# A change to a kernel

A Trainium2 kernel in Tile. Each change is traced through the code before it is run; then its result is given, and at the end why.

## The inputs

From the reference program:

~~~python
D_MODEL = 1024
BATCH = 1
SEQ = 256
DEPTH = 1
GRID_W = 64
CTX_LEN = 256
RET_HEADS = 8
RET_QK_DIM = 128
RET_V_DIM = 256
RET_QK = RET_HEADS * RET_QK_DIM
RET_V = RET_HEADS * RET_V_DIM
RET_CHUNK = 128
ROPE_BASE = 10000.0
CONV_DIM = D_MODEL
CONV_WIDTH = 31
N_BRANCHES = 2
N_GROUPS = 4
EXPERTS_PER_GROUP = 8
N_EXPERTS = N_GROUPS * EXPERTS_PER_GROUP
EXPERT_TOP_K = 2
EXPERT_FF = 512
LN_EPS = 1e-5
ALPHA = (2.0 * DEPTH) ** 0.25
BETA = (8.0 * DEPTH) ** -0.25
Q_OFF = 0
K_OFF = Q_OFF + RET_QK
V_OFF = K_OFF + RET_QK
G_OFF = V_OFF + RET_V
GLU_OFF = G_OFF + RET_V
GATE_OFF = GLU_OFF + 2 * CONV_DIM
IN_COLS = GATE_OFF + N_BRANCHES * D_MODEL
kernel_name = 'hybrid_retention_conformer_hmoe_block'
~~~

The reference program's inputs, by name, type and shape:

~~~text
x: float32 [1, 256, 1024]
c: float32 [1, 1024]
ctx: float32 [1, 256, 1024]
c_ctx: float32 [1024]
w_ada: float32 [1, 1024, 6144]
b_ada: float32 [1, 6144]
w_in: float32 [1, 1024, 10240]
b_in: float32 [1, 10240]
ret_decay_fwd: float32 [1, 8]
ret_decay_bwd: float32 [1, 8]
w_ret_out: float32 [1, 2048, 1024]
conv_dw: float32 [1, 31, 1024]
conv_dw_b: float32 [1, 1024]
conv_ln_g: float32 [1, 1024]
conv_ln_b: float32 [1, 1024]
w_conv_out: float32 [1, 1024, 1024]
b_conv_out: float32 [1, 1024]
w_mix_out: float32 [1, 1024, 1024]
b_mix_out: float32 [1, 1024]
ln1_g: float32 [1, 1024]
ln1_b: float32 [1, 1024]
w_router_grp: float32 [1, 1024, 4]
b_router_grp: float32 [1, 4]
w_router_exp: float32 [1, 1024, 32]
b_router_exp: float32 [1, 32]
w_exp_gate: float32 [1, 32, 1024, 512]
w_exp_up: float32 [1, 32, 1024, 512]
w_exp_down: float32 [1, 32, 512, 1024]
ln2_g: float32 [1, 1024]
ln2_b: float32 [1, 1024]
~~~

## The kernel

This version passes the check below. Parts that the changes do not touch are left out, as marked.

~~~python
import numpy as np
from contextlib import ExitStack
import concourse.bass as bass
import concourse.tile as tile
from concourse import mybir
from concourse._compat import with_exitstack
F32 = mybir.dt.float32
BF16 = mybir.dt.bfloat16
F32R = mybir.dt.float32r
I32 = mybir.dt.int32
AF = mybir.ActivationFunctionType
ALU = mybir.AluOpType
AX = mybir.AxisListType
PSUM = bass.MemoryType.PSUM
D = 1024
NT = 256
P = 128
K_OFF, V_OFF, G_OFF, GLU_OFF, GATE_OFF = 1024, 2048, 4096, 6144, 8192
TAPS = 31
PAD = 15
NE = 32
CAP = 64
# ... lines 23 to 38 left out
BUFS = {"W8": 4, "Q8": 3, "X8": 4, "Y8": 6, "U8": 4, "T1": 5, "b2": 2}
@with_exitstack
def tile_block(ctx, tc, a, out):
    nc = tc.nc
    V, S, G, T = nc.vector, nc.scalar, nc.gpsimd, nc.tensor
    sb = ctx.enter_context(tc.tile_pool(name="sb", bufs=1))
# ... lines 45 to 50 left out
    def big(tag, shape, name, dt=F32):
        return sb.tile(shape, dt, tag=tag, name=name, bufs=BUFS[tag])
    def row1(name, shape=(P, NT)):
        return sb.tile(list(shape), F32, tag="T1", name=name, bufs=BUFS["T1"])
    def small(shape, name, dt=F32):
        return sb.tile([P] + list(shape), dt, name=name)
# ... lines 57 to 60 left out
    def load(dst, src):
        nc.sync.dma_start(dst, src)
# ... lines 63 to 65 left out
        nc.sync.dma_start(dst, bass.AP(tensor=src.tensor, offset=src.offset, ap=[[0, P], [1, n]]))
    def bc(ap, shape):
        return ap.to_broadcast([P] + list(shape))
# ... lines 69 to 72 left out
    def load_rows(w, r0, c0, name, tag="W8"):
# ... lines 74 to 77 left out
        T.matmul(ps, st[0], mv[0], start=start, stop=False)
        T.matmul(ps, st[0], mv[1], start=False, stop=False)
        T.matmul(ps, st[1], mv[0], start=False, stop=stop)
    def keep_clock(n):
        ps = misc(f"clk{len(clk)}")
        clk.append(ps)
        for _ in range(n):
            T.matmul(ps[:, 0:P], ident, onef, start=True, stop=True)
    clk = []
    def proj_t(ps, wq, act, nk=8):
# ... lines 88 to 90 left out
    def rstd_ops(dst, var, ve, t, scale=1.0):
# ... lines 92 to 94 left out
        for _ in range(3):
# ... lines 96 to 111 left out
        V.tensor_scalar(ve, var, EPS, None, op0=ALU.add)
# ... lines 113 to 117 left out
        V.scalar_tensor_tensor(dst, t, 1.5, dst, op0=ALU.add, op1=ALU.mult)
# ... lines 119 to 121 left out
    class Slice:
        def __init__(self, src, name):
            self.src, self.name, self.q = src, name, None
        def emit(self):
            if self.q is not None:
                return
            src = self.src()
# ... lines 129 to 133 left out
    def lazy(fn, *args):
        box = []
        def get():
            if not box:
                box.append(fn(*args))
            return box[0]
# ... lines 140 to 143 left out
        for _ in range(min(n, len(conv_ops))):
# ... lines 145 to 171 left out
    ident = sb.tile([P, P], F32, name="ident")
    G.iota(ident, pattern=[[1, P]], base=0, channel_multiplier=-1, allow_small_or_imprecise_dtypes=True)
    tri = sb.tile([P, P], BF16, name="tri")
    V.tensor_scalar(tri, ident, 0.0, None, op0=ALU.is_gt)
    V.tensor_scalar(ident, ident, 0.0, None, op0=ALU.is_equal)
    V.scalar_tensor_tensor(tri, ident, float(BIG), tri, op0=ALU.mult, op1=ALU.add)
# ... lines 178 to 180 left out
    V.tensor_scalar(oner, ident, 0.0, 1.0, op0=ALU.mult, op1=ALU.add)
    onef = oner.bitcast(F32)
    zero = sb.tile([1, P], F32R, name="zero")
    V.tensor_scalar(zero, onef[0:1], 0.0, None, op0=ALU.mult)
    slot = sb.tile([P, CAP], F32, name="slot")
    G.iota(slot, pattern=[[1, CAP]], base=BIG, channel_multiplier=0, allow_small_or_imprecise_dtypes=True)
    before = sb.tile([P, 8, 8], F32, name="before")
    G.iota(before, pattern=[[-1, 8], [1, 8]], base=0, channel_multiplier=0, allow_small_or_imprecise_dtypes=True)
    V.tensor_scalar(before, before, 0.0, None, op0=ALU.is_gt)
    enum = sb.tile([P, NE], F32, name="enum")
    G.iota(enum, pattern=[[1, NE]], base=0, channel_multiplier=0, allow_small_or_imprecise_dtypes=True)
    zp = sb.tile([P, 8, NT + 2 * PAD], F32, tag="zp", name="zp", bufs=1)
# ... lines 193 to 198 left out
    for i, nm in enumerate(("ret_decay_fwd", "ret_decay_bwd")):
# ... lines 200 to 202 left out
        S.activation(l1, l1, AF.Exp, scale=-1.0)
        V.tensor_scalar(l2, l1, 1.0, None, op0=ALU.add)
# ... lines 205 to 210 left out
        V.scalar_tensor_tensor(lg, lgx, 0.0, l1, op0=ALU.min, op1=ALU.subtract)
# ... lines 212 to 220 left out
        ps = misc("pps")
# ... lines 222 to 228 left out
        for i, nm in enumerate(("conv_dw_b", "conv_ln_g", "conv_ln_b", "b_conv_out")):
# ... lines 230 to 266 left out
        ps, w = adas[cb], adas["w", cb, r]
# ... lines 268 to 273 left out
    def ada_mod(cb):
        row = adas["r", cb]
        pt = misc(f"adt{cb}", (P, 4, P))
# ... lines 277 to 288 left out
        ps = misc("pps2")
# ... lines 290 to 296 left out
        ps = misc("pbs")
        T.transpose(ps[:, 0:80], brow, ident[:80, :80])
        V.tensor_copy(bcol, ps[:, 0:80])
        ps = misc("pts", (P, 8, 32))
# ... lines 301 to 322 left out
    def conv_pair(c0):
# ... lines 324 to 328 left out
        def tap_(j, ct):
            dst = ac[ct] if j else zp[:, ct, 0:NT]
# ... lines 331 to 339 left out
    def load_glu(hb, r):
        t = big("W8", [P, 4, 512], f"wz{hb}_{r}")
        for h in range(2):
            c0 = GLU_OFF + D * h + 256 * hb
# ... lines 344 to 347 left out
    def glu(hb):
        ws = gws[hb] = [lazy(load_glu, hb, r) for r in range(2)]
        box = {}
        def mm(kq, q, between=None):
# ... lines 352 to 355 left out
            for i in range(2):
                for h in range(2):
                    if between and (i, h) in between:
                        between[(i, h)]()
                    cs = slice(256 * h + P * i, 256 * h + P * i + P)
# ... lines 361 to 389 left out
        for _ in range(n):
# ... lines 391 to 437 left out
    rope = sb.tile([P, 2, NT], F32, tag="rope", name="rope", bufs=1)
# ... lines 439 to 447 left out
    def rope_out(dst, ps, bcl, name):
        t = row1(name)
        S.activation(dst, ps, AF.Identity, bias=bcol[:, bcl:bcl + 1])
        S.activation(t[0:64], ps[64:128], AF.Identity, bias=bcol[64:128, bcl:bcl + 1])
        S.activation(t[64:128], ps[0:64], AF.Identity, bias=bcol[0:64, bcl:bcl + 1])
        V.tensor_mul(dst, dst, rope[:, 0])
        V.tensor_mul(t, t, rope[:, 1])
        V.tensor_add(dst, dst, t)
    def proj_k(h):
# ... lines 457 to 460 left out
        def mm(q):
            if hh == 0:
                qks[p] = big("X8", [P, 2, 3, NT], f"qk{p}")
# ... lines 464 to 466 left out
        def post():
            rope_out(qks[p][:, hh, 0], box["ps"][:, 0], 8 + h, f"rk{h}")
            S.activation(qks[p][:, hh, 1], box["ps"][:, 1], AF.Identity, bias=bcol[:, 8 + h:9 + h])
# ... lines 470 to 485 left out
    def proj_n(c0, acts, emit, name, ntap):
        ws = [lazy(load_rows, w_in, 512 * r, c0, f"{name}w{r}") for r in range(2)]
        box = {}
        def mm(kq, wq):
            if kq == 0:
                i = 2 * (len(nbias) % 2)
                nbias.append(name)
                box["b"] = slab[:, i:i + 2].rearrange("p i n -> p (i n)")
                bcast(box["b"], a["b_in"][0, c0:c0 + 512], 512)
                box["ps"] = [acc(f"{name}p{i}") for i in range(len(acts))]
            for i, (act, t0) in enumerate(acts):
                for kk in range(2):
                    k = 2 * kq + kk
                    mm3(box["ps"][i], (act[0][:, k, t0:t0 + P], act[1][:, k, t0:t0 + P]),
                        (wq[0][:, kk, :], wq[1][:, kk, :]), k == 0, k == 7)
# ... lines 501 to 503 left out
        for kq in range(4):
            step(lambda q, kq=kq: mm(kq, q), post if kq == 3 else None,
                 Slice(lambda kq=kq: ws[kq // 2]()[:, 2 * (kq % 2):2 * (kq % 2) + 2, :], f"{name}q{kq}"), ntap)
            yield
    def proj_v(p):
        def emit(i, ps, b):
            if i == 0:
                vs[p] = big("X8", [P, 4, 512], f"v{p}")
            V.tensor_add(vs[p][:, i], ps, b)
        return proj_n(V_OFF + 512 * p, [(ulat, 0), (ulat, P), (uctx, 0), (uctx, P)], emit, f"v{p}", NTAP[3])
    def proj_g(p):
        def emit(i, ps, b):
            if i == 0:
                srs[p] = big("Y8", [P, 2, 2, 512], f"sr{p}")
            V.tensor_add(srs[p][:, 0, i], ps, b)
            S.activation(srs[p][:, 0, i], srs[p][:, 0, i], AF.Silu)
        return proj_n(G_OFF + 512 * p, [(ulat, 0), (ulat, P)], emit, f"g{p}", NTAP[4])
    def decay_a(p):
        for h in (2 * p, 2 * p + 1):
            dp = dps[h] = big("Y8", [P, 2, 4, NT], f"dp{h}")
            S.activation(dp[:, 0, 0:2], dist[:, 0], AF.Exp, scale=lg[:, h:h + 1])
            S.activation(dp[:, 1, 0:2], dist[:, 1], AF.Exp, scale=lg[:, 8 + h:9 + h])
    def decay_b(p):
        for h in (2 * p, 2 * p + 1):
            dp = dps[h]
            S.activation(dp[:, 0, 2:4], dist[:, 2], AF.Exp, scale=lg[:, h:h + 1])
            S.activation(dp[:, 1, 2:4], dist[:, 3], AF.Exp, scale=lg[:, 8 + h:9 + h])
        for h in (2 * p, 2 * p + 1):
# ... lines 532 to 534 left out
            for t in range(2):
                G.tensor_add(dp[:, 0, t, t * P:(t + 1) * P], dp[:, 0, t, t * P:(t + 1) * P], ident)
    def decay(pos_, p):
        return call(pos_, step, lambda _: decay_a(p)) + call(pos_ + 1, step, lambda _: decay_b(p))
    def scores(h):
# ... lines 540 to 547 left out
        def post():
            dp = dps[h]
            for s in range(2):
                V.scalar_tensor_tensor(dp[:, 1, 2 * s:2 * s + 2], box[s], KSCALE, dp[:, 0, 2 * s:2 * s + 2],
                                       op0=ALU.mult, op1=ALU.mult)
        step(mm, post)
    def retain(p):
# ... lines 555 to 564 left out
        def post():
            st = sb.tile([P, 4, 6], F32, tag="st", name=f"st{p}", bufs=2)
            mv = sb.tile([P, 4, 2], F32, tag="mv", name=f"mv{p}", bufs=2)
            rs = sb.tile([P, 4], F32, tag="rs", name=f"rs{p}", bufs=2)
# ... lines 569 to 573 left out
            def fill(i):
                if more:
                    more.pop(0)()
                elif i >= 2 and i % 3 != 1:
# ... lines 578 to 583 left out
            while more:
                fill(0)
            box["n"] = mv, rs
        def post2():
            sr, (mv, rs) = srs[p], box["n"]
            for i in range(4):
                hh, t = divmod(i, 2)
                o = sr[:, 1, t, hh * NT:(hh + 1) * NT]
                V.tensor_scalar(o, box[hh][:, t], mv[:, i, 0:1], rs[:, i:i + 1], op0=ALU.subtract, op1=ALU.mult)
# ... lines 593 to 600 left out
    last = []
    def ret_t(p, c2):
        box = {}
        def mm(_):
            if c2 == 0:
                rTs[p] = big("Y8", [P, 2, 4, NT], f"rT{p}", F32R)
            ps = box["ps"] = misc(f"rt{p}_{c2}", (P, 2, NT))
            for cc in range(2):
                for t in range(2):
                    T.transpose(ps[:, cc, t * P:(t + 1) * P],
                                srs[p][:, 1, t, (2 * c2 + cc) * P:(2 * c2 + cc + 1) * P], ident)
        def post():
            rT, ps = rTs[p], box["ps"]
            S.activation(rT[:, 0, 2 * c2:2 * c2 + 2], ps, AF.Copy)
            V.tensor_sub(rT[:, 1, 2 * c2:2 * c2 + 2], ps, rT[:, 0, 2 * c2:2 * c2 + 2].bitcast(F32))
        step(mm, post)
    def ret_out(p):
        ws = [lazy(load_rows, a["w_ret_out"][0], 512 * p, 512 * ch, f"wro{p}_{ch}") for ch in range(2)]
        for i in range(4):
            ch, c2 = divmod(i, 2)
# ... lines 621 to 629 left out
                    V.tensor_copy(yaT[:, 2 * i:2 * i + 2], box["ps"])
                else:
                    V.tensor_add(yaT[:, 2 * i:2 * i + 2], yaT[:, 2 * i:2 * i + 2], box["ps"])
            step(mm, post, Slice(lambda ch=ch, c2=c2: ws[ch]()[:, :, 256 * c2:256 * c2 + 256], f"qro{p}_{i}"), NTAP[5])
            yield
    arow = dr.tile([8, 512], F32, name="arow")
    def ada_rest(cb):
        box = {}
        def b2(name, dt=F32, n=P):
            return sb.tile([n, 512], dt, tag="b2", name=f"{name}{cb}", bufs=2)
        def mul_r(r):
            w = box["w"] = load_rows(w_ada, 512 * r, 512 * cb, f"wa{cb}_{r}", "X8")
            if r == 0:
                box["ac"], box["bb"] = b2("aac"), b2("bad", n=1)
                gload(box["bb"], a["b_ada"][:, 512 * cb:512 * cb + 512])
            G.tensor_mul(w, w, bc(pcol[:, 4 * r:4 * r + 4, None], (4, 512)))
# ... lines 646 to 652 left out
        def split():
            ac = box["w"][:, 0]
            box["q"] = hi, lo = b2("ahi", F32R), b2("alo", F32R)
            S.activation(hi, ac, AF.Copy)
            G.tensor_sub(lo, ac, hi.bitcast(F32))
        def total():
# ... lines 659 to 661 left out
            S.activation(box["w"][0:1, 1], ps[0:1], AF.Copy)
# ... lines 663 to 665 left out
    def side_plan():
        rest = [ada_rest(cb) for cb in range(4, 12)]
        ops = [None] * SIDE0 + [None] * (8 * SIDE)
        for i, r in enumerate(rest):
            for j, fn in enumerate(r):
                if fn is not None:
                    n = SIDE0 + SIDE * i + j
                    while len(ops) <= n:
                        ops.append(None)
# ... lines 675 to 677 left out
    def arow_bcast(dst, sec):
        bcast(dst, arow[sec - 4:sec - 2].rearrange("r c -> (r c)"), D)
    nbox = {}
    def conv_mean(_):
        while conv_ops:
            conv_ops.pop(0)()
        mu = misc("cmu")[:, 0:NT]
        T.matmul(mu, onef, csum, start=True, stop=True)
        V.scalar_tensor_tensor(zc, mu[:, None, :].to_broadcast([P, 8, NT]), -1.0 / D, zc,
                               op0=ALU.mult, op1=ALU.add)
    def conv_sq(_):
        sq = nbox["sq"] = big("Y8", [P, 8, NT], "sq")
        S.activation(sq, zc, AF.Square)
# ... lines 691 to 695 left out
    def conv_rstd():
        crs, ve, t = row1("crs"), row1("crsv"), row1("crst")
        nbox["rs"] = crs
        def newton():
            for _ in range(3):
                G.tensor_mul(t, crs, crs)
                G.tensor_mul(t, t, ve)
                G.tensor_scalar(t, t, -0.5, 1.5, op0=ALU.mult, op1=ALU.add)
                G.tensor_mul(crs, crs, t)
        return rstd_ops(crs, nbox["var"], ve, t, 1.0 / D)[0:2] + [newton]
    def conv_norm(E, k0):
        return lambda _: E.tensor_mul(zc[:, k0:k0 + 4], zc[:, k0:k0 + 4],
                                      nbox["rs"][:, None, :].to_broadcast([P, 4, NT]))
    def conv_act(ct):
        def go(_):
            if ct == 0:
                nbox["z"] = (big("U8", [P, 8, NT], "zh", F32R), big("U8", [P, 8, NT], "zl", F32R))
            zT = nbox["z"]
            z = row1(f"zs{ct}")
            S.activation(z, zc[:, ct], AF.Silu, scale=pcol[:, 40 + ct:41 + ct], bias=pcol[:, 48 + ct:49 + ct])
            S.activation(zT[0][:, ct], z, AF.Copy)
# ... lines 717 to 720 left out
    def gate(i, ct):
        hb = ct // 2
        if (i, hb) not in gw_:
            gw_[i, hb] = lazy(load_cols, w_in, GATE_OFF + D * i + 256 * hb, f"wg{i}_{hb}")
        cs = slice((ct % 2) * P, (ct % 2) * P + P)
# ... lines 726 to 729 left out
        def post():
            if ct % 4 == 0 and i == 0:
                if ct:
                    y_split(ct - 1)
                sg_[ct // 4] = big("X8", [P, 2, 4, NT], f"sg{ct}")
            S.activation(sg_[ct // 4][:, i, ct % 4], box["ps"][:, 0:NT], AF.Sigmoid,
                         bias=bcol[:, 64 + 8 * i + ct:65 + 8 * i + ct])
        step(mm, post, Slice(lambda: gw_[i, hb]()[:, :, cs], f"qg{i}_{ct}"))
    def conv_out(ct):
# ... lines 739 to 741 left out
        cs = slice((ct % 2) * P, (ct % 2) * P + P)
# ... lines 743 to 746 left out
        def post():
            if ct == 0:
                ybox["y"] = (big("X8", [P, 8, NT], "yh", F32R), big("X8", [P, 8, NT], "yl", F32R))
            sa, y = sg_[ct // 4][:, 0, ct % 4], sg_[ct // 4][:, 1, ct % 4]
            V.scalar_tensor_tensor(y, box["ps"][:, 0:NT], pcol[:, 56 + ct:57 + ct], y, op0=ALU.add, op1=ALU.mult)
# ... lines 752 to 754 left out
        step(mm, post, Slice(lambda: gw_["c", hb]()[:, :, cs], f"qco{ct}"))
    def y_split(ct):
        y = sg_[ct // 4][:, 1, ct % 4]
        S.activation(ybox["y"][0][:, ct], y, AF.Copy)
# ... lines 759 to 764 left out
    def cols(dst, src):
        load(dst.rearrange("p (r k) -> p r k", r=2), src.rearrange("(r p k) -> p r k", r=2, k=4))
    def arow_flat(sec):
        return arow[sec - 4:sec - 2].rearrange("r c -> (r c)")
    def rows_load(_):
        arow_bcast(tmp[:, 1], 4)
        bcast(tmp[:, 0], a["b_mix_out"][0], D)
        arow_bcast(gtf, 10)
    def rows_load2(_):
        for q in range(2):
            ln1[q] = row1(f"ln1_{q}")
            G.memset(ln1[q], 0.0)
            for i, nm in enumerate(("ln1_g", "ln1_b")):
                gload(ln1[q][64 * i:64 * i + 33:32], a[nm].rearrange("o (c q f) -> q (o c) f", c=2, q=2)[q])
# ... lines 779 to 783 left out
    def rows_use(_):
        for t in range(2):
            V.scalar_tensor_tensor(xr[:, t], xr[:, t], ALPHA, tmp[:, 0], op0=ALU.mult, op1=ALU.add)
        G.tensor_scalar(cf[:, 0], cf[:, 0], 1.0, 1.0, op0=ALU.mult, op1=ALU.add)
# ... lines 788 to 792 left out
    gtf = sb.tile([P, D], F32, name="gtf")
    xr = big("Y8", [P, 2, D], "xr")
    tmp = big("Y8", [P, 2, D], "tmp")
    ln1 = {}
    def weave(main, *sides):
        at = {}
        for side in sides:
            for pos_, fn in side:
                at.setdefault(pos_, []).append(fn)
        n = 0
        for g in main:
            for _ in g:
                n += 1
                for fn in at.pop(n, []):
# ... lines 807 to 823 left out
    body = ["X8"] + ["W8"] * 3 + ["Q8", "W8"] + ["Q8"] * 2 + ["X8"] * 2
    first = ["S8", "X8"] + ["Y8"] * 4 + ["zp", "U8"] + body + ["Y8"]
    cyc = ["S8", "X8"] + ["Y8"] * 3 + body[1:] + ["Y8"]
    slots = first + ["S8", "X8"] + ["Y8"] * 4 + ["U8"] + body[1:] + ["Y8"]
    while len(slots) < NCYC:
        slots += ["S8", "X8"] + ["Y8"] * 4 + body[1:] + ["Y8"]
    while len(slots) < 6 * NE - 24:
        slots += cyc
    while len(slots) < 6 * NE:
        slots += ["S8", "X8"] + body + ["Y8"]
    wts = {}
    plan = []
    for e0 in range(0, NE, 2):
        for e in (e0, e0 + 1):
            for nm in ("gate", "up"):
                plan += [(e, nm, r) for r in range(2)]
        if e0 == 0:
            plan = [(0, "gate", 1), (0, "up", 1), (1, "gate", 1), (1, "up", 1),
# ... lines 842 to 863 stand in the diff
    step(distances2)
    weave([one(proj_k, 1), one(proj_q, 0), one(proj_q, 1), proj_v(0), proj_g(0)], decay(4, 0))
    for p in range(3):
        h = 2 * p
        weave([one(proj_k, h + 2), one(proj_k, h + 3), one(proj_q, h + 2), one(proj_q, h + 3),
               proj_v(p + 1), proj_g(p + 1), ret_out(p)],
              call(1, scores, h), call(2, scores, h + 1), call(4, retain_all, p),
# ... lines 871 to 874 left out
    weave([one(gate, 0, 0), one(gate, 0, 1), one(gate, 1, 0), one(gate, 1, 1),
           one(gate, 0, 2), one(gate, 0, 3), one(gate, 1, 2), one(gate, 1, 3), ret_out(3)],
          call(1, scores, 6), call(2, scores, 7), call(4, lambda: last.append(retain(3))), call(QPOS, step, lambda _: last[0]()),
# ... lines 878 to 891 left out
    for ct in range(4, 8):
        conv_out(ct)
        if ct == NL[9]:
            step(lambda _: load(xr, a["x"][0].rearrange("(t p) d -> p t d", p=P)))
# ... lines 896 to 899 left out
    def mix_q(cb, kq, box):
        def mm(q):
# ... lines 902 to 908 left out
            for n, t in order:
                for kk in range(2):
                    k = 2 * n + kk
                    mm3(box["ps"][t], (yT[0][:, k, t * P:(t + 1) * P], yT[1][:, k, t * P:(t + 1) * P]),
                        (box[n][0][:, kk, :], box[n][1][:, kk, :]), k == 0, k == 7)
        def post():
            if kq == 3:
                cs = slice(512 * cb, 512 * cb + 512)
                r_ = [sb.tile([P, 512], F32, tag="b2", name=f"r{cb}_{t}", bufs=2) for t in range(2)]
                for t in range(2):
                    V.tensor_mul(r_[t], box["ps"][t], tmp[:, 1, cs])
                    V.tensor_add(xr[:, t, cs], xr[:, t, cs], r_[t])
                    V.bn_stats(st1[:, t, cb], xr[:, t, cs])
# ... lines 922 to 925 left out
    wr = sb.tile([P, 8, 36], F32, tag="wr", name="wr", bufs=1)
    rb = small((36,), "rb")
    def router_load(_):
        wrg = row1("wrg", (P, 2, 16))
        gload(wrg, a["w_router_grp"][0].rearrange("(r p k) e -> p r (k e)", p=P, r=2))
        wre = row1("wre", (P, 2, 128))
# ... lines 932 to 934 left out
        for o, n, nm in ((0, 4, "b_router_grp"), (4, 32, "b_router_exp")):
            gload(rb[:, o:o + n], bass.AP(tensor=a[nm].tensor, offset=a[nm].offset, ap=[[0, P], [1, n]]))
    def router_fold(_):
        wf = tmp[:, 0, 0:288].rearrange("p (k e) -> p k e", k=8)
        G.tensor_mul(wf, wr, bc(fsh[:, :, None], (8, 36)))
        G.tensor_mul(wr, wr, bc(fsc[:, :, None], (8, 36)))
        V.tensor_reduce(wsum[:, 0], wf.rearrange("p k e -> p e k"), op=ALU.add, axis=AX.X)
        V.tensor_reduce(wsum[:, 1], wr.rearrange("p k e -> p e k"), op=ALU.add, axis=AX.X)
    def router_fold2(_):
        ps = misc("rbias")[:, 0:72].rearrange("p (i e) -> p i e", i=2)
        T.matmul(ps, onef, wsum, start=True, stop=True)
# ... lines 946 to 948 left out
    xrk = xr.rearrange("p t (r q k) -> p t r k q", r=2, k=4)
    rtr = {}
    def router_t(r, t):
        if "x" not in rtr:
            rtr["x"] = big("U8", [P, 8, NT], "xnT")
            rtr["pl"] = [acc(f"plog{i}") for i in range(2)]
        ps = misc(f"ut{r}{t}", (P, 4, P))
        for k in range(4):
            T.transpose(ps[:, k], xrk[:, t, r, k], ident)
        S.activation(rtr["x"][:, 4 * r:4 * r + 4, t * P:(t + 1) * P], ps, AF.Copy)
# ... lines 959 to 966 left out
    for cb in range(2):
# ... lines 968 to 982 left out
                step(lambda _: load_root("root1"))
    side_plan()
    run_steps()
    assert not side_ops and not conv_ops
    load_to(NL[8])
    lns = [sb.tile([P, 512], F32R, tag="b2", name=f"lns{q}", bufs=2) for q in range(2)]
    for q in range(2):
# ... lines 990 to 996 stand in the diff
    router_mm(0, 0)
    router_mm(0, 1)
    keep_clock(KC0)
    router_t(1, 1)
    router_mm(1, 0)
    keep_clock(KC1)
    router_mm(1, 1)
# ... lines 1004 to 1006 left out
    V.tensor_scalar(ng1, mv1[:, :, 0], -1.0, None, op0=ALU.mult)
    rstd_pair(rs1, mv1[:, :, 1], "l1")
    V.tensor_mul(nb1, ng1, rs1)
    for t in range(2):
        V.scalar_tensor_tensor(L[:, t], wsum[:, 1], ng1[:, t:t + 1], rtr["pl"][t][:, 0:36],
                               op0=ALU.mult, op1=ALU.add)
        V.scalar_tensor_tensor(L[:, t], L[:, t], rs1[:, t:t + 1], rb, op0=ALU.mult, op1=ALU.add)
# ... lines 1014 to 1021 stand in the diff
        cmp, rk = row1(name + "c", (P, 2, 2, n, n)), small((2, n), name)
        gt, eq = cmp[:, 0], cmp[:, 1]
        vi, vj = bc(val[:, :, :, None], (2, n, n)), bc(val[:, :, None, :], (2, n, n))
        V.tensor_tensor(eq, vi, vj, op=ALU.is_equal)
        V.tensor_tensor(gt, vi, vj, op=ALU.is_gt)
        V.tensor_mul(eq, eq, bc(before[:, None, 0:n, 0:n], (2, n, n)))
        V.tensor_add(gt, gt, eq)
        V.tensor_reduce(rk, gt.rearrange("p t i j -> p t j i"), op=ALU.add, axis=AX.X)
        return rk
    og, m8 = small((2, 4), "og"), small((2, 8), "m8")
    ig4, ig = row1("ig4", (P, 2, 4, 8)), small((2, 8), "ig")
    M, W = sb.tile([P, 2, 32], BF16, name="M"), small((2, 32), "W")
    def spread(dst, v8):
        V.tensor_mul(dst.rearrange("p t (g j) -> p t g j", g=4), bc(v8[:, :, None, :], (2, 4, 8)),
                     bc(og[:, :, :, None], (2, 4, 8)))
    V.tensor_scalar(og, rank(lgr, 4, "rkg"), 1.0, None, op0=ALU.is_lt)
    V.tensor_mul(ig4, ler, bc(og[:, :, :, None], (2, 4, 8)))
# ... lines 1039 to 1046 stand in the diff
        return qx.tile(list(shape), F32, tag=tag, name=name, bufs=2)
    def keep_clock2(n, tag="mi"):
        if n:
            pclk = bank(tag, f"clkq{len(clk)}")
            clk.append(pclk)
            for _ in range(n):
                T.matmul(pclk[:, 0:P], ident, onef, start=True, stop=True)
    lnb = {}
    for cb in range(2):
# ... lines 1056 to 1067 left out
    def weights():
# ... lines 1069 to 1071 left out
        V.tensor_reduce(gm, lgr, op=ALU.max, axis=AX.X)
        V.tensor_sub(ge, lgr, bc(gm, (2, 4)))
        S.activation(ge, ge, AF.Exp)
        V.tensor_reduce(em, ig, op=ALU.max, axis=AX.X)
        V.tensor_sub(ig, ig, bc(em, (2, 8)))
        S.activation(ig, ig, AF.Exp)
        V.tensor_reduce(gs, ge, op=ALU.add, axis=AX.X)
        V.reciprocal(gs, gs)
        V.tensor_reduce(es, ig, op=ALU.add, axis=AX.X)
        V.reciprocal(es, es)
        V.tensor_mul(ig, ig, bc(es, (2, 8)))
        V.tensor_mul(ig, ig, m8)
        V.tensor_reduce(sw, ig, op=ALU.add, axis=AX.X)
        V.reciprocal(sw, sw)
        V.tensor_mul(sw, sw, gs)
        V.tensor_mul(ig, ig, bc(sw, (2, 8)))
        spread(W, ig)
# ... lines 1089 to 1100 stand in the diff
        xe[c] = big("X8" if c == 1 else "U8", [P, 8, 4 * CAP], f"xe{c}")
        if c == 0:
            V.tensor_copy(pos, ppos)
        yield
        for k2 in (2, 3, 0, 1):
            ps = bank("mi", f"ga{c}_{k2}", (P, 2, 4 * CAP))
# ... lines 1107 to 1113 stand in the diff
                    V.tensor_scalar(xe[c][:, k], ps[:, kk], fsc[:, k:k + 1], fsh[:, k:k + 1],
                                    op0=ALU.mult, op1=ALU.add)
# ... lines 1116 to 1124 stand in the diff
        for hf in range(2):
            T.matmul(ps[64 * hf:64 * hf + 64, j], xe[c][:, k, CAP * i:CAP * i + CAP],
                     w[:, k % 4, NT * hf:NT * hf + NT], start=start, stop=stop)
    def swiglu(e, ps):
        h = row1(f"h{e}")
        S.activation(h, ps[:, 0], AF.Silu)
        V.tensor_mul(h, h, ps[:, 1])
        return h
    def hidden(e):
        ps = bank("gu", f"gu{e}", (P, 2, NT))
        for j in range(2):
            for k in range(8):
                gate_up(ps, e, j, k, k == 0, k == 7)
        return swiglu(e, ps)
# ... lines 1139 to 1145 stand in the diff
                    for k in range(4 * r, 4 * r + 4):
                        gate_up(ps[e], e, j, k, False, j == 1 and k == 3)
            if r:
                rest()
# ... lines 1150 to 1160 stand in the diff
        if e0 == 0:
# ... lines 1162 to 1176 stand in the diff
        hT.append(hidden_t(e0 + 1, hs[1]))
        next(side, None)
        ds_ = {}
# ... lines 1180 to 1207 stand in the diff
        ds_[1] = sb.tile([P, 512], F32, tag="b2", name=f"ds{e0}_1", bufs=2)
        def stats(t, q):
            V.bn_stats(st2[:, t, q], yacc[:, t, 256 * q:256 * q + 256])
        def down_half(q):
# ... lines 1212 to 1218 stand in the diff
        scatter(0)
        product(ps[1], 1, half[1])
        for q in range(2):
            for t in range(2):
                stats(t, q)
        down_scale(1)
        py = {}
# ... lines 1226 to 1232 stand in the diff
            for t in range(2):
                stats(t, 2 + q)
    def overflow():
        room = row1("room", (P, 5, NE))
        wov, we, eq = room[:, 0:2], room[:, 2:4], room[:, 4]
        V.tensor_scalar(wov, pos, float(BIG + CAP - 1), None, op0=ALU.is_gt)
        V.tensor_mul(wov, wov, W)
        e_f = small((1,), "e_f")
        V.memset(e_f, 0.0)
        wc = small((2, 1), "wc")
        hid = big("U8", [P, 2, 4, NT], "ohid")
        ow = big("Y8", [P, 4, 512], "ow")
        hn = hid[:, 0].rearrange("p (t j) n -> p t (j n)", t=2)
        hTo = hid[:, 1]
        xoT = big("Y8", [P, 8, NT], "xoT")
        for k in range(8):
# ... lines 1249 to 1255 stand in the diff
                    V.tensor_add(xoT[:, k], xoT[:, k], pt)
            V.tensor_scalar(xoT[:, k], xoT[:, k], fsc[:, k:k + 1], fsh[:, k:k + 1], op0=ALU.mult, op1=ALU.add)
        with tc.For_i(0, NE, 1) as e:
            V.tensor_scalar(eq, enum, e_f, None, op0=ALU.is_equal)
            V.tensor_mul(we, wov, bc(eq[:, None, :], (2, NE)))
            V.tensor_reduce(wc, we, op=ALU.add, axis=AX.X)
            V.tensor_scalar(e_f, e_f, 1.0, None, op0=ALU.add)
            pg = {}
            for nm, tag in (("gate", "gu"), ("up", "dn")):
                w = a[f"w_exp_{nm}"][0][bass.ds(e, 1)].rearrange("o (r p k) f -> p r (o k) f", p=P, r=2)
                for t in range(2):
                    pg[nm, t] = bank(tag, f"o{nm}{t}")
                for r in range(2):
                    load(ow, w[:, r])
                    for t in range(2):
                        for k in range(4):
                            T.matmul(pg[nm, t], xoT[:, 4 * r + k, t * P:(t + 1) * P], ow[:, k],
                                     start=(r == 0 and k == 0), stop=(r == 1 and k == 3))
            for t in range(2):
                S.activation(hn[:, t], pg["gate", t], AF.Silu)
                V.tensor_mul(hn[:, t], hn[:, t], pg["up", t])
            for j in range(2):
                pt = bank("mi", f"oht{j}", (P, 2, NT))
                for jj in range(2):
                    for t in range(2):
                        cc = 2 * j + jj
                        T.transpose(pt[:, jj, t * P:(t + 1) * P], hn[:, t, cc * P:(cc + 1) * P], ident)
                V.tensor_copy(hTo[:, 2 * j:2 * j + 2], pt)
            wd = a["w_exp_down"][0][bass.ds(e, 1)].rearrange("o (c p) d -> p (o c) d", p=P)
            for cb in range(2):
                cs = slice(512 * cb, 512 * cb + 512)
                load(ow, wd[:, :, cs])
                for t in range(2):
                    py = bank("y", f"oy{cb}_{t}")
                    for cc in range(4):
                        T.matmul(py, hTo[:, cc, t * P:(t + 1) * P], ow[:, cc], start=(cc == 0), stop=(cc == 3))
                    r_ = sb.tile([P, 512], F32, tag="b2", name=f"oyr{cb}_{t}", bufs=2)
                    V.tensor_mul(r_, py, gtf[:, cs])
                    V.scalar_tensor_tensor(yacc[:, t, cs], r_, wc[:, t], yacc[:, t, cs],
# ... lines 1295 to 1301 stand in the diff
        for i, op in enumerate((ALU.mult, ALU.add)):
            for t in range(2):
                if i:
                    V.scalar_tensor_tensor(yacc[:, t, cs], lnb[1, cb], ALPHA, yacc[:, t, cs], op0=ALU.mult, op1=op)
                else:
                    V.scalar_tensor_tensor(yacc[:, t, cs], xr[:, t, cs], ALPHA, lnb[0, cb], op0=ALU.mult, op1=op)
    next(g0)
    next(g0)
    def rest():
# ... lines 1311 to 1317 stand in the diff
        V.tensor_reduce(cnt, pcnt[:, 0:NE], op=ALU.max, axis=AX.X)
        V.tensor_copy(cnt_i, cnt)
    ln2 = None
    for e0 in range(0, NE, 2):
        load_to(6 * e0 + len(first))
        side = iter(())
        if e0 % 4 == 2 and e0 + 2 < NE:
            side = gather(e0 // 4 + 1)
        expert_pair(e0, side)
# ... lines 1327 to 1334 stand in the diff
        if e0 == LN2[0]:
            ln2 = big("Y8", [P, 2, D], "ln2")
            gload(ln2[0:1, 0], a["ln2_g"])
            gload(ln2[0:1, 1], a["ln2_b"])
        if e0 == LN2[1]:
            for i in range(4):
                ps = bank("mi", f"l2r{i}")
                cs = slice(512 * (i % 2), 512 * (i % 2) + 512)
                T.matmul(ps, onef[0:1], ln2[0:1, i // 2, cs], start=True, stop=True)
                S.activation(ln2[:, i // 2, cs], ps, AF.Copy)
# ... lines 1345 to 1349 left out
    V.scalar_tensor_tensor(nb2, mv2[:, :, 0], -1.0, rs2, op0=ALU.mult, op1=ALU.mult)
    for cb in (1, 0):
        cs = slice(512 * cb, 512 * cb + 512)
        S.activation(yacc[:, 1, cs], yacc[:, 1, cs], AF.Identity, scale=rs2[:, 1:2], bias=nb2[:, 1:2])
    for E, t, cb in ((V, 0, 0), (V, 0, 1), (G, 1, 1), (V, 1, 0)):
        cs = slice(512 * cb, 512 * cb + 512)
        o = yacc[:, t, cs]
        if t:
            E.tensor_mul(o, o, ln2[:, 0, cs])
            E.tensor_add(o, o, ln2[:, 1, cs])
        else:
            E.scalar_tensor_tensor(o, o, mv2[:, 0, 0:1], ln2[:, 0, cs], op0=ALU.subtract, op1=ALU.mult)
            E.scalar_tensor_tensor(o, o, rs2[:, 0:1], ln2[:, 1, cs], op0=ALU.mult, op1=ALU.add)
        nc.sync.dma_start(out[0, P * t:P * t + P, cs], o)
def constants():
# ... lines 1365 to 1367 left out
    ang = np.concatenate([(t // 64).astype(np.float32)[:, None] * inv,
                          (t % 64).astype(np.float32)[:, None] * inv], axis=-1)
    cos, sin = np.cos(ang.astype(np.float64)).T, np.sin(ang.astype(np.float64)).T
    tab = np.stack([np.concatenate([cos, cos]), np.concatenate([-sin, sin])], axis=1)
    return {"rope_tab": np.ascontiguousarray(tab.astype(np.float32))}
_INS = ["x", "c", "ctx", "c_ctx", "w_ada", "b_ada", "w_in", "b_in", "ret_decay_fwd", "ret_decay_bwd",
        "w_ret_out", "conv_dw", "conv_dw_b", "conv_ln_g", "conv_ln_b", "w_conv_out", "b_conv_out",
        "w_mix_out", "b_mix_out", "ln1_g", "ln1_b", "w_router_grp", "b_router_grp", "w_router_exp",
        "b_router_exp", "w_exp_gate", "w_exp_up", "w_exp_down", "ln2_g", "ln2_b"]
_OUTS = [((1, NT, D), "float32")]
# ... lines 1378 to 1394 left out
~~~

## The check

Each version is built for the chip and then run in the instruction-level simulator with its race detector on. The run must end, and the outputs must be finite and agree with the reference within bounds. A version can fail by a data race, a semaphore race, a deadlock, NaN or inf, wrong values, a read of memory that it has not written, or a refusal by the build. The simulator fills memory that was never written with NaN and refuses most reads of bytes that still belong to an earlier tile. Tile gives a tile its slot at its first write; tiles of one tag take their slots in the order in which the code first writes them, while other ready work may be reordered; a deadlock over slots is found when the kernel is built.

## Change 1, to the kernel above

~~~diff
--- before.py
+++ after.py
@@ -842,22 +842,27 @@
                     (0, "gate", 0), (0, "up", 0), (1, "gate", 0), (1, "up", 0)]
         plan += [(e, "down", cb) for cb in range(2) for e in (e0, e0 + 1)]
     ends = []
+    def load_cols_of(which, c0, n):
+        for t, src, d0 in which:
+            for h in range(2):
+                load(t[:, 2 * h:2 * h + 2, c0:c0 + n], src[h][:, :, d0 + c0:d0 + c0 + n])
     def load_to(n):
         while len(wts) < min(n, len(plan)):
             i = len(wts)
             e, nm, r = plan[i]
-            if nm == "down":
-                src = a["w_exp_down"][0, e].rearrange("(c p) d -> p c d", p=P)[:, :, 512 * r:512 * r + 512]
+            t = sb.tile([P, 4, 512], F32, tag=slots[i], name=f"w{nm}{e}_{r}", bufs=BUFS.get(slots[i], 1))
+            if nm != "down":
+                load(t, a[f"w_exp_{nm}"][0, e, 512 * r:512 * r + 512].rearrange("(p k) f -> p k f", p=P))
+            elif e < NE - 2:
+                t = t.rearrange("p (j c) f -> p j (c f)", j=2)
+                load(t, a["w_exp_down"][0, e, 256 * r:256 * r + 256].rearrange("(p j) d -> p j d", j=2))
             else:
-                src = a[f"w_exp_{nm}"][0, e, 512 * r:512 * r + 512].rearrange("(p k) f -> p k f", p=P)
-            t = sb.tile([P, 4, 512], F32, tag=slots[i], name=f"w{nm}{e}_{r}", bufs=BUFS.get(slots[i], 1))
-            ends.append((t, src))
-            if i < len(plan) - 2:
-                load(t, src)
-            elif i == len(plan) - 1:
-                for q in range(2):
-                    for t_, src_ in ends[-2:]:
-                        load(t_[:, :, 256 * q:256 * q + 256], src_[:, :, 256 * q:256 * q + 256])
+                ends.append((t, a["w_exp_down"][0, e].rearrange("(h p j) d -> h p j d", h=2, j=2), 512 * r))
+                if r == 0:
+                    load_cols_of(ends[-1:], 0, 512)
+                elif i == len(plan) - 1:
+                    load_cols_of(ends[-2:], 0, 256)
+                    load_cols_of(ends[-2:], 256, 256)
             wts[e, nm, r] = t
     step(distances)
     proj_k(0)
@@ -990,7 +995,9 @@
         cs = slice(256 * q, 256 * q + 256)
         S.activation(lns[0][:, cs], ln1[q], AF.Copy)
         G.tensor_sub(lns[1][:, cs], ln1[q], lns[0][:, cs].bitcast(F32))
-    xns = (big("U8", [P, 2, D], "xnh", F32R), big("U8", [P, 2, D], "xnl", F32R))
+    xns = [big("U8", [P, 2, D], f"xn{s}", F32R).rearrange("p t (r k q) -> p t r k q", r=2, k=4) for s in "hl"]
+    def xn_low(E, t, r):
+        E.tensor_sub(xns[1][:, t, r], xrk[:, t, r], xns[0][:, t, r].bitcast(F32))
     mv1 = small((2, 2), "mv1")
     rs1, nb1, ng1 = small((2,), "rs1"), small((2,), "nb1"), small((2,), "ng1")
     router_t(1, 0)
@@ -1014,8 +1021,8 @@
     S.activation(xr[:, 0], xr[:, 0], AF.Identity, scale=rs1[:, 0:1], bias=nb1[:, 0:1])
     G.tensor_scalar(xr[:, 1], xr[:, 1], rs1[:, 1:2], nb1[:, 1:2], op0=ALU.mult, op1=ALU.add)
     for t in range(2):
-        S.activation(xns[0][:, t], xr[:, t], AF.Copy)
-    G.tensor_sub(xns[1][:, 0], xr[:, 0], xns[0][:, 0].bitcast(F32))
+        S.activation(xns[0][:, t], xrk[:, t], AF.Copy)
+    xn_low(G, 0, slice(0, 2))
     lgr = L[:, :, 0:4]
     ler = L[:, :, 4:36].rearrange("p t (g j) -> p t g j", g=4)
     def rank(val, n, name):
@@ -1039,8 +1046,7 @@
     V.tensor_reduce(ig, ig4.rearrange("p t g j -> p t j g"), op=ALU.add, axis=AX.X)
     V.tensor_scalar(m8, rank(ig, 8, "rke"), 2.0, None, op0=ALU.is_lt)
     spread(M, m8)
-    late = [slice(512, 1024), slice(0, 512)]
-    V.tensor_sub(xns[1][:, 1, late[0]], xr[:, 1, late[0]], xns[0][:, 1, late[0]].bitcast(F32))
+    xn_low(V, 1, 1)
     psx.close()
     qx = ctx.enter_context(tc.tile_pool(name="qx", bufs=2, space=PSUM))
     def bank(tag, name, shape=(P, 512)):
@@ -1089,12 +1095,12 @@
     cnt = small((1,), "cnt")
     cnt_i = small((1,), "cnt_i", I32)
     xe = {}
-    xnhk = [u.rearrange("p t (r q k) -> p t r k q", r=2, k=4) for u in xns]
-    ohq = sb.tile([P, 4, 2, 4, CAP], F32, tag="zp", name="ohq", bufs=1)
+    ohq = sb.tile([P, 4, 2, 4, CAP], F32R, tag="zp", name="ohq", bufs=1)
+    dhs = [ohq[:, 2 + cb].rearrange("p t e s -> p (t e s)") for cb in range(2)]
     ohrs = {}
     st2 = small((2, 4, 6), "st2")
     def gather(c):
-        ohr = ohrs[c] = sb.tile([P, 2, 4, CAP], F32R, tag="rope", name=f"ohr{c}", bufs=1)
+        ohr = ohrs[c] = ohq[:, c % 2] if c else sb.tile([P, 2, 4, CAP], F32R, tag="rope", name="ohr", bufs=1)
         for t in range(2):
             V.tensor_tensor(ohr[:, t], bc((pos if c else ppos)[:, t, 4 * c:4 * c + 4, None], (4, CAP)),
                             bc(slot[:, None, :], (4, CAP)), op=ALU.is_equal)
@@ -1107,7 +1113,7 @@
             for kk in range(2):
                 k = 2 * k2 + kk
                 for i, (t, s) in enumerate(((0, 0), (0, 1), (1, 0), (1, 1))):
-                    T.matmul(ps[:, kk], xnhk[s][:, t, k // 4, k % 4], ohr[:, t], start=(i == 0), stop=(i == 3))
+                    T.matmul(ps[:, kk], xns[s][:, t, k // 4, k % 4], ohr[:, t], start=(i == 0), stop=(i == 3))
             for kk in range(2):
                 k = 2 * k2 + kk
                 if kk and c:
@@ -1116,9 +1122,6 @@
                 else:
                     S.activation(xe[c][:, k], ps[:, kk], AF.Identity, scale=fsc[:, k:k + 1], bias=fsh[:, k:k + 1])
             yield
-    def gather_w(c):
-        for t in range(2):
-            V.tensor_mul(ohq[:, c % 4, t], ohrs[c][:, t].bitcast(F32), bc(W[:, t, 4 * c:4 * c + 4, None], (4, CAP)))
     def gate_up(ps, e, j, k, start, stop):
         c, i = divmod(e, 4)
         w = wts[e, ("gate", "up")[j], k // 4]
@@ -1139,7 +1142,7 @@
     def first_hidden():
         ps = [bank("gu", f"gu{e}", (P, 2, NT)) for e in range(2)]
         for e in range(2):
-            T.matmul(ps[e], zero, xns[0][0:1, 0, 0:512], start=True, stop=False)
+            T.matmul(ps[e], zero, xns[0][0:1, 0, 0], start=True, stop=False)
         for r in (1, 0):
             for e in range(2):
                 for j in range(2):
@@ -1150,11 +1153,13 @@
         return [swiglu(e, ps[e]) for e in range(2)]
     def hidden_t(e, h):
         pt = bank("mi", f"ht{e}", (P, 2, P))
+        hj = h.rearrange("p (q j) -> p j q", j=2)
         for j in range(2):
-            T.transpose(pt[:, j], h[:, j * P:(j + 1) * P], ident)
+            T.transpose(pt[:, j], hj[:, j], ident)
         hT = row1(f"hT{e}", (P, 2, P))
         V.tensor_copy(hT, pt)
         return hT
+    behind = []
     def expert_pair(e0, side):
         c, i = divmod(e0, 4)
         next(side, None)
@@ -1162,15 +1167,24 @@
             hs = first_hidden()
         else:
             hs = [hidden(e0)]
+            while behind:
+                behind.pop(0)()
             next(side, None)
             hs.append(hidden(e0 + 1))
             next(side, None)
         hT = [hidden_t(e0, hs[0])]
         pt = bank("mi", f"st{e0}")
         for t in range(2):
-            T.transpose(pt[:, t * P:(t + 1) * P], ohq[:, c % 4, t, i:i + 2].rearrange("p e s -> p (e s)"), ident)
-        sT = row1(f"sT{e0}")
+            T.transpose(pt[:, t * P:(t + 1) * P],
+                        ohq[:, c % 2, t, i:i + 2].rearrange("p e s -> p (e s)").bitcast(F32), ident)
+        for t in range(2):
+            T.matmul(pt[:, NT:NT + 2], ohq[:, c % 2, t, i:i + 2].rearrange("p e s -> p (e s)").bitcast(F32),
+                     W[:, t, e0:e0 + 2], start=(t == 0), stop=(t == 1))
+        sT = sb.tile([P, NT], F32R, tag="T1", name=f"sT{e0}", bufs=BUFS["T1"])
+        ws = sb.tile([P, 1], F32, tag="ws", name=f"ws{e0}", bufs=2)
         V.tensor_copy(sT, pt[:, 0:NT])
+        for x in range(2):
+            V.tensor_copy(ws[64 * x:64 * x + 64], pt[64 * x:64 * x + 64, NT + x:NT + x + 1])
         last = e0 + 2 == NE
         if last:
             keep_clock2(KT[0], "gu")
@@ -1180,28 +1194,47 @@
         def product(ps, cb, cs):
             for ch in range(4):
                 for x in range(2):
+                    if last:
+                        w = wts[e0 + x, "down", cb][:, ch, cs]
+                    else:
+                        w = wts[e0 + x, "down", ch // 2][:, ch % 2, 512 * cb:512 * cb + 512]
                     T.matmul(ps[64 * x:64 * x + 64], hT[x][:, ch % 2, 64 * (ch // 2):64 * (ch // 2) + 64],
-                             wts[e0 + x, "down", cb][:, ch, cs], start=(ch == 0), stop=(ch == 3))
+                             w, start=(ch == 0), stop=(ch == 3))
                     if last and (cb, ch, x) == (0, 0, 0):
                         keep_clock2(KT[1], "gu")
         def down(cb):
             ps = bank("dn", f"dn{e0}_{cb}")
             product(ps, cb, slice(0, 512))
             ds_[cb] = sb.tile([P, 512], F32, tag="b2", name=f"ds{e0}_{cb}", bufs=2)
-            V.tensor_mul(ds_[cb], ps, gtf[:, 512 * cb:512 * cb + 512])
+            weigh(ds_[cb], ps, slice(512 * cb, 512 * cb + 512))
+            if not last:
+                d, dh = ds_[cb], dhs[cb]
+                dl = sb.tile([P, 512], F32R, tag="b2", name=f"dl{e0}_{cb}", bufs=2)
+                S.activation(dh, d, AF.Copy)
+                V.tensor_sub(dl, d, dh.bitcast(F32))
+                ds_[cb] = dh, dl
+        def weigh(dst, ps, cs):
+            V.scalar_tensor_tensor(dst, ps, ws, gtf[:, cs], op0=ALU.mult, op1=ALU.mult)
         def scatter(cb):
             cs = slice(512 * cb, 512 * cb + 512)
             for t in range(2):
                 py = bank("y", f"y{e0}_{cb}_{t}")
-                T.matmul(py, sT[:, t * P:(t + 1) * P], ds_[cb], start=True, stop=True)
+                st_ = sT[:, t * P:(t + 1) * P]
+                if last:
+                    T.matmul(py, st_.bitcast(F32), ds_[cb], start=True, stop=True)
+                else:
+                    for i in range(2):
+                        T.matmul(py, st_, ds_[cb][i], start=(i == 0), stop=(i == 1))
                 V.tensor_add(yacc[:, t, cs], yacc[:, t, cs], py)
         if not last:
             down(0)
             down(1)
             next(side, None)
             scatter(0)
-            scatter(1)
+            behind.append(lambda: scatter(1))
             next(side, None)
+            if e0 == NE - 4:
+                behind.pop()()
             return
         half = [slice(256 * q, 256 * q + 256) for q in range(2)]
         ps = [bank("dn", f"dn{e0}_1_{q}")[:, 0:256] for q in range(2)]
@@ -1212,7 +1245,7 @@
             product(ps[q], 1, half[q])
             down_scale(q)
         def down_scale(q):
-            V.tensor_mul(ds_[1][:, half[q]], ps[q], gtf[:, 512 + 256 * q:768 + 256 * q])
+            weigh(ds_[1][:, half[q]], ps[q], slice(512 + 256 * q, 768 + 256 * q))
         load_root("root2")
         down(0)
         down_half(0)
@@ -1226,7 +1259,7 @@
         for q in range(2):
             for t in range(2):
                 py[t] = bank(("y", "gu")[q], f"y{e0}_1_{t}_{q}")[:, 0:256]
-                T.matmul(py[t], sT[:, t * P:(t + 1) * P], ds_[1][:, half[q]], start=True, stop=True)
+                T.matmul(py[t], sT[:, t * P:(t + 1) * P].bitcast(F32), ds_[1][:, half[q]], start=True, stop=True)
             cs = slice(512 + 256 * q, 768 + 256 * q)
             for t in range(2):
                 V.tensor_add(yacc[:, t, cs], yacc[:, t, cs], py[t])
@@ -1249,7 +1282,7 @@
             for s in range(2):
                 pt = bank("mi", f"oxt{k}_{s}", (P, 2, P))
                 for t in range(2):
-                    T.transpose(pt[:, t], xnhk[s][:, t, k // 4, k % 4].bitcast(F32), ident)
+                    T.transpose(pt[:, t], xns[s][:, t, k // 4, k % 4].bitcast(F32), ident)
                 if s == 0:
                     V.tensor_copy(xoT[:, k], pt)
                 else:
@@ -1295,7 +1328,7 @@
                                            op0=ALU.mult, op1=ALU.add)
     g0 = gather(0)
     next(g0)
-    V.tensor_sub(xns[1][:, 1, late[1]], xr[:, 1, late[1]], xns[0][:, 1, late[1]].bitcast(F32))
+    xn_low(V, 1, 0)
     yacc = xr
     for cb in range(2):
         cs = slice(512 * cb, 512 * cb + 512)
@@ -1311,7 +1344,7 @@
         for _ in g0:
             pass
         weights()
-        gather_w(0)
+        V.tensor_copy(ohq[:, 0], ohrs[0].bitcast(F32))
         pcnt = bank("dn", "pcnt")
         for t in range(2):
             T.matmul(pcnt[:, 0:NE], oneh, M[:, t], start=(t == 0), stop=(t == 1))
@@ -1327,8 +1360,6 @@
         for _ in side:
             pass
         load_to(6 * e0 + 12 + len(cyc))
-        if e0 % 4 == 2 and e0 + 2 < NE:
-            gather_w(e0 // 4 + 1)
         if e0 == NE - 4:
             with tc.If(nc.values_load(cnt_i[0:1, 0:1], min_val=0, max_val=NT) > CAP):
                 overflow()
~~~

### Trace

1. Hunks in order.
- load_to: new load_cols_of. Down weights for e < 30 become rows 256r..256r+255 as [P, 2, 1024]. For e = 30, 31 they are column halves, loaded in pieces. Tags from slots[i] are unchanged.
- xns: U8 tiles viewed p t r k q, new xn_low.
- The hi copy reads xrk. xn_low(G, 0, slice(0, 2)).
- xn_low(V, 1, 1).
- ohq (tag zp) becomes F32R. dhs alias ohq[:, 2:4]. ohr for c > 0 is ohq[:, c % 2].
- Gather matmul reads xns[s][:, t, k//4, k%4].
- gather_w removed.
- first_hidden moving operand xns[0][0:1, 0, 0].
- hidden_t transposes stride-2 columns. New list behind.
- expert_pair drains behind, adds a matmul into pt[:, 256:258], an F32R sT (T1) and ws (tag ws, bufs 2).
- product indexing, weigh, dl (tag b2, bufs 2), dh, two-pass scatter, scatter(1) deferred.
- down_scale, last scatter bitcast, overflow transpose.
- xn_low(V, 1, 0), copy ohrs[0] to ohq[:, 0], gather_w call removed.

2. Down layout. hidden puts f half hf on partitions 64hf+slot, column n, so f = 256hf + n. hj[:, j] picks n = 2q + j. Then hT[q, j, 64hf+slot] is f = 256hf + 2q + j. In product, j = ch%2 and hf = ch//2. Non-last: tile r = ch//2 holds row 256r + 2p + j at [:, j], with columns 512cb onward. These match. Last: t[:, 2h+j] = row 256h + 2p + j, and index ch = 2h + j gives h = ch//2, j = ch%2. This also matches. Tile bytes stay 4·512·4 = 8 KiB.

3. Coverage of the last loads. The final plan order is (30,0), (31,0), (30,1), (31,1). The r = 0 entries load 512 columns at once with d0 = 0. (30,1) is appended unloaded. At i = len(plan)−1, ends[-2:] is both r = 1 tiles, loaded at 0..255 and 256..511 with d0 = 512. Every byte read by half[q] is written. The source keeps a contiguous last dim.

4. xns layout. The old xnhk gave d = 512r + 4q + k. The new storage [t, r, k, q] is copied from xrk[:, t], whose d is also 512r + 4q + k. The hi part is written for both t. The lo part: t = 0 both r, t = 1 r = 1, then t = 1 r = 0 after the first next(g0), before any matmul. The activation operand xrk[:, t] has three free dims. The GpSimd sub is SBUF only. xns[0][0:1, 0, 0] is 4×128 = 512 elements times zero, the same count as before.

5. ohq slots. Does gather(c) overwrite a one-hot still needed? ohq[:, 0] is copied in rest(), inside first_hidden, before the pair-0 transpose is traced. gather(1) runs in pair 2 and writes slot 1 while pair 2 reads slot 0. gather(2) runs in pair 6 and writes slot 0, last read by pair 2. gather(7) runs in pair 26 and writes slot 1, last read in pair 22. Pairs 28 and 30 read slot 1. Deferred scatter reads sT, not ohq. Slots 2 and 3 are written by `S.activation(dh, d, AF.Copy)` before scatter reads them. Each is 2·4·64 = 512 elements.

6. Routing weight. ws[x·64+s] = Σ_tok onehot·W[tok, e0+x], from column NT+x, partitions 64x..64x+63. W is written by weights() in rest(). The Trainium skill, page "PSUM — Partial Sum Buffer", says first_mm clears the bank's written-bits but not its data. The transposed columns 0..255 therefore survive and are not accumulated afterwards. t = 0 starts the group and t = 1 adds, with no other PE write to that bank between them. An empty slot gives ws = 0. weigh has one PSUM tensor input, with ws as a pointer scalar in SBUF. Each slot holds at most one token, so the weight moves from sT to d exactly.

7. Tag b2 has two slots. Pair e0 writes, in order, ds0, dl0, ds1, dl1, and both down calls are traced before scatter(0). Does a tile wait on a slot whose release needs it?
- ds0 takes slot A. dl0 takes slot B.
- ds0's readers are the dh copy and `V.tensor_sub(dl, d, ...)`. After them A is released and ds1 takes A.
- dl1 is written by `V.tensor_sub(dl, d, dh)`, which reads ds1, so A cannot free first. It needs B.
- B frees after scatter(0)'s four matmuls on dl0/dh0.
- Those need sT, dh0, dl0 and y banks py(0,0) and py(0,1). None depends on dl1.
- From pair 2 on, the y banks were last held by the previous pair's scatter(1), whose adds need nothing of this pair.
- py(0,0) and py(0,1) fit in bufs 2 without waiting on this pair's adds.
The graph has no cycle provided the scheduler issues scatter(0) on PE while the dl1 sub waits. The matmuls run on PE and need no vector instruction traced after that sub, so this holds even in trace order: sT, ws, dl0 and the earlier y adds all precede it.

8. Next pair: dl1 holds B and A is free. ds0' takes A. dl0' needs B, released by the deferred scatter(1), which is traced after hidden(e0+2) and before down. The dh1 overwrite is traced after that scatter, so the write-after-read order is tracked. At pair 28, `behind.pop()()` runs scatter(1) before the If block, so overflow's oyr tiles find b2 released. Pair 30 uses ds_[1] and ds0, two slots. In a deferred scatter ds_[1] keeps the tuple in the closure, and each column of yacc receives every scatter before its stats. The lnb lines are left out. The lns tiles are read before the loop, as before.

9. Tag T1 has five slots, and sT now lives until the deferred scatter. Sequence: sT(prev) and h0 are live, then scatter(1) frees sT(prev), then h1, hT0 (h0 freed), sT, hT1. The peak is three: h1, hT0, sT, then hT0, sT, hT1. The deferred scatter needs no new T1 slot. In pair 28, sT is released before the `room` tile. ws needs at most two live.

10. Precision. The old scatter was one fp32 matmul. The new one uses an exact 0/1 sT with a hi + lo split, the same scheme as xns and rT. The copy of PSUM to an F32R tile has the same form as the ohr write. ohq is now both F32R matmul operand and bitcast source. The Trainium skill does not say how the builder checks this. Every writer writes it through the F32R view.

11. Removed gather_w: its read of ohrs and W goes away. The rope slot now holds one ohr, read by the gather(0) matmuls and the copy. In pt, the vector copies follow all PE writes in trace order, so there is no overlap on the bank. SBUF growth is only ws.

12. Forecast. No fault follows from the printed lines. The riskiest new access is dl1 waiting for a b2 slot. It closes because scatter(0)'s `T.matmul(py, st_, ds_[cb][i], ...)` depends on nothing traced after the dl1 sub. A pass is expected, with a slot deadlock the remaining risk.

Verdict before the run: it passes the check (chance of passing: 72 in 100).

### Result

The version passed the check. It also gave the right result on a Trainium2 chip.

## Why change 1 passed

A near version deadlocked:

~~~text
DeadlockException: Deadlock detected!
Tile oyr0_0_7882 (needed by I-7722, BassTileConditionalBlock from kernel.py::1361) is waiting for a slot of tag 'b2' of pool 'sb' (bufs=2); only 1 of that tag's slots is held (by ds28_1_7678), but this control-flow block can't start until as many are free as its body uses.
If the tiles on a line above must be live at the same time, raise bufs= for their tag or give some of them another tag.
  line 1419, in kernel: with tile.TileContext(nc) as tc:
~~~

From that version to this one (the hunks that bear on the fault; 5 others are left out):

~~~diff
--- before.py
+++ after.py
@@ -1208,7 +1210,8 @@
             if not last:
                 d, dh = ds_[cb], dhs[cb]
+                dl = sb.tile([P, 512], F32R, tag="b2", name=f"dl{e0}_{cb}", bufs=2)
                 S.activation(dh, d, AF.Copy)
-                V.tensor_sub(d.bitcast(F32R), d, dh.bitcast(F32))
-                ds_[cb] = dh, d.bitcast(F32R)
+                V.tensor_sub(dl, d, dh.bitcast(F32))
+                ds_[cb] = dh, dl
         def weigh(dst, ps, cs):
             V.scalar_tensor_tensor(dst, ps, ws, gtf[:, cs], op0=ALU.mult, op1=ALU.mult)
@@ -1231,4 +1234,6 @@
             behind.append(lambda: scatter(1))
             next(side, None)
+            if e0 == NE - 4:
+                behind.pop()()
             return
         half = [slice(256 * q, 256 * q + 256) for q in range(2)]
~~~

The easiest place to break is the deferred scatter. `behind.append(lambda: scatter(1))` keeps a tile of the two-slot tag b2 live until the next `expert_pair` runs `behind.pop(0)()`. After pair 28 the `tc.If` around overflow() is traced before the next pair, and its body writes `oyr{cb}_{t}` under tag b2.

The deciding rule comes from the message: a control-flow block cannot start until as many slots of the tag are free as its body uses. The near version lacked `if e0 == NE - 4: behind.pop()()`. There the low part was written in place (`ds_[cb] = dh, d.bitcast(F32R)`), so ds28_1 stayed held until scatter(1). That scatter was traced in pair 30, after the block. This matches the message: oyr0_0_7882 waits, ds28_1_7678 holds one of two slots. One slot is free, but the block waits for the second, which only that scatter frees, and the scatter comes after the block.

In this version the held tile would be dl28_1. The pop traces scatter(1) of pair 28 before the If, so both b2 slots are released. Dropping only those two lines from this version is not run; the same deadlock through dl28_1 is likely.

The original kernel has the same If and the same oyr tiles. There `scatter(1)` ran directly after `scatter(0)`, so no b2 tile crossed the block.

The trace in hindsight. Step 8 decided it: it tied `behind.pop()()` at pair 28 to b2 being free before the If block. Step 12 ranked the dl1 wait above this, while the near version's deadlock came at the block. Step 5 says "Deferred scatter reads sT, not ohq": it also reads `dhs[1]`, which is `ohq[:, 3]`; it reads neither one-hot slot, so the conclusion holds. Step 10 likens the copy of PSUM into sT to the ohr write, but that write is a `V.tensor_tensor` compare; the closer precedent is the copy of `ps` into rT. The result settles step 7's slot cycle and step 10's doubt about the F32R ohq: the build accepted both. Step 8 set aside the left-out lnb lines and rested on the lns reads, which are not printed.

To carry over. When a change defers a consumer into the next trip of an unrolled loop, list every conditional block traced between the producer and the deferred consumer. Check that, for each tag the block's body uses, the tiles still held across it leave as many slots free as the body needs.
